# A change to a kernel

A Trainium2 kernel in raw Bass. Each change is traced through the code before it is run; then its result is given, and at the end why.

## The inputs

From the reference program:

~~~python
D_MODEL = 1024
BATCH = 1
SEQ = 256
DEPTH = 4
CHUNK = 64
N_MIXERS = 3
EPS = 1e-6
D_FF = 4 * D_MODEL
MEM_LEN = 256
X_HEADS = 4
X_HEAD_DIM = 256
X_WIDTH = X_HEADS * X_HEAD_DIM
SSM_D_INNER = 2 * D_MODEL
SSM_HEAD_DIM = 64
SSM_HEADS = SSM_D_INNER // SSM_HEAD_DIM
SSM_GROUPS = 8
SSM_HPG = SSM_HEADS // SSM_GROUPS
SSM_STATE = 128
SSM_CONV = 4
SSM_BC = SSM_GROUPS * SSM_STATE
SSM_CONV_DIM = SSM_D_INNER + 2 * SSM_BC
SSM_IN = SSM_D_INNER + SSM_CONV_DIM + SSM_HEADS + X_WIDTH
DIFF_HEADS = 8
DIFF_HEAD_DIM = 64
DIFF_V_DIM = 2 * DIFF_HEAD_DIM
DIFF_QK = DIFF_HEADS * 2 * DIFF_HEAD_DIM
DIFF_WIDTH = DIFF_HEADS * DIFF_V_DIM
DIFF_IN = 2 * DIFF_QK + DIFF_WIDTH + X_WIDTH
Q_BLOCK = 128
SGU_BLOCK = 128
SGU_GROUPS = 8
SGU_WIDTH = D_MODEL
SGU_GROUP_DIM = SGU_WIDTH // SGU_GROUPS
SGU_IN = 2 * SGU_WIDTH + X_WIDTH
N_SSM = (DEPTH + 2) // 3
N_DIFF = (DEPTH + 1) // 3
N_SGU = DEPTH // 3
kernel_name = 'hybrid_streaming_encoder_trunk'
~~~

The reference program's inputs, by name, type and shape:

~~~text
x: float32 [1, 256, 1024]
mem: float32 [1, 256, 1024]
norm_mix: float32 [4, 1024]
norm_ffn: float32 [4, 1024]
mem_norm: float32 [1024]
w_mem_kv: float32 [4, 1024, 2048]
xq_norm: float32 [4, 256]
xk_norm: float32 [4, 256]
w_ff1: float32 [4, 1024, 4096]
w_ff2: float32 [4, 4096, 1024]
w_in_ssm: float32 [2, 1024, 7200]
ssm_conv_w: float32 [2, 4, 4096]
ssm_conv_b: float32 [2, 4096]
ssm_dt_bias: float32 [2, 32]
ssm_a_log: float32 [2, 32]
ssm_d: float32 [2, 32]
ssm_gate_norm: float32 [2, 2048]
w_out_ssm: float32 [2, 3072, 1024]
w_in_diff: float32 [1, 1024, 4096]
diff_q_norm: float32 [1, 64]
diff_k_norm: float32 [1, 64]
diff_lq1: float32 [1, 64]
diff_lk1: float32 [1, 64]
diff_lq2: float32 [1, 64]
diff_lk2: float32 [1, 64]
diff_sub_norm: float32 [1, 128]
w_out_diff: float32 [1, 2048, 1024]
w_in_sgu: float32 [1, 1024, 3072]
sgu_v_norm: float32 [1, 1024]
sgu_w_s: float32 [1, 8, 128, 128]
sgu_b_s: float32 [1, 8, 128]
w_out_sgu: float32 [1, 2048, 1024]
~~~

## The kernel

This version passes the check below. Parts that the changes do not touch are left out, as marked.

~~~python
import math
from contextlib import ExitStack
import numpy as np
import concourse.bass as bass
from concourse import mybir
F32 = mybir.dt.float32
F32R = mybir.dt.float32r
I32 = mybir.dt.int32
ALU = mybir.AluOpType
ACT = mybir.ActivationFunctionType
AX = mybir.AxisListType
P = 128
D, SEQ, DEPTH, DFF = 1024, 256, 4, 4096
MEM = 256
TT = SEQ // P
XH, XD = 4, 256
DIN, SH, SG, SHD, SN, TAPS = 2048, 32, 8, 64, 128, 4
HPG = SH // SG
GW = DIN // SG
BC = SG * SN
XBC = DIN + 2 * BC
# ... lines 22 to 25 left out
UK = 2
UNIT = UK * COLS
RING = 4
AHEAD = 4
KIND = [i % 3 for i in range(DEPTH)]
SSM, DIFF, SGU = 0, 1, 2
# ... lines 32 to 35 left out
PC = {}
# ... lines 37 to 39 left out
    PC[_name] = _n
# ... lines 41 to 44 left out
CN = {"ident": 0, "upto": 128, "after": 256, "dist": 384, "sgu_mask": 384 + 384}
NCN = CN["sgu_mask"] + 128
# ... lines 47 to 58 left out
        self.banks, self.readers = banks, (act, dve)
        self.done = self.act = self.dve = 0
        self.before = []
# ... lines 62 to 71 left out
        self.done = plan.n_jobs
# ... lines 73 to 80 left out
class Plan:
    def __init__(self):
        self.steps, self.units, self.release = [], [], []
        self.n_jobs = self.n_act = self.n_dve = self.n_used = 0
        self.last, self.pair, self.misc = {}, 1, (4, 5, 6, 7)
        self.misc_at = 0
        self.threads, self.parts, self.n = [], {}, {}
# ... lines 88 to 90 left out
    def count(self, what):
        self.n[what] = self.n.get(what, 0) + 1
        return self.n[what]
    def step(self, kind, **kw):
        kw["kind"] = kind
        kw.setdefault("w", len(self.units))
        self.steps.append(kw)
        self.n[kind, "placed"] = self.n.get((kind, "placed"), 0) + 1
        a, d, p = COST.get(kind, (0, 0, 0))
        self.work(a, d, p)
        return kw
# ... lines 102 to 109 left out
        banks = (2 * self.pair, 2 * self.pair + 1)
        self.until(lambda: all(b not in self.last or self.last[b].is_read() for b in banks))
        return Job(self, banks, act, dve)
    def misc_job(self, act, dve, read=True):
        for _ in range(len(self.misc)):
            self.misc_at += 1
            bank = self.misc[self.misc_at % len(self.misc)]
            if bank not in self.last or self.last[bank].is_read():
                break
        job = Job(self, (bank,), act, dve)
        job.finish(self)
        if read:
            job.read_act(self)
            job.read_dve(self)
        return job
# ... lines 125 to 155 left out
    def unit(self, form, src, weight, job, first, last, part, at=None, nf=0, then=None):
# ... lines 157 to 161 left out
        else:
            self.n_used += 1
            self.release.append(("used", self.n_used))
        on = self.low_part_on(u)
        self.lo_on.append(on)
# ... lines 167 to 173 stand in the diff
    def block(self, form, src, weight, col, job, then):
        for n in range(4):
            self.unit(form, src, (weight, n * UK, col), job, n == 0, n == 3, self.parts[src][n], ((2 * n, 2 * n + 1),) * 2,
                      then=then if n == 3 else None)
    def evac(self, job, evac, **kw):
# ... lines 179 to 181 left out
    def turn(self, src, m, dst, hi, lo, gain, ready):
        job = self.misc_job(True, True)
        self.step("turn", src=src, m=m, dst=dst, hi=hi, lo=lo, gain=gain, ready=ready, job=job)
        return job
    def sum_squares(self, src, nb, x_dve=0):
        self.step("ssq", src=src, nb=nb, n=self.count("ssq"), x_dve=x_dve, rms=self.n.get("rms", 0), rms_ffn=self.n.get("rms_ffn", 0))
    def rms(self, what):
        n = self.count("rms")
        self.step("rms", what=what, n=n, ssq=self.n["ssq"])
        return n
# ... lines 192 to 211 stand in the diff
            yield 2
            for m in range(2):
                tj = self.misc_job(True, False)
                self.step("nt_turn", m=m, nt=job.dve, dst=dst, tile=tile + 2 * m, gain=gain, job=tj)
            self.ready[dst, tile // 4] = tj.act
# ... lines 217 to 223 stand in the diff
        return job
    def key(self, i, n):
        self.normed("mem", ("w_mem_kv", i), n * COLS, 2, ("m", self.r_m), "kT", n, ("xk", i))
    def value(self, i, n):
        self.v_act[n] = self.plain("nat", "mem", ("w_mem_kv", i), (2 + n) * COLS, "v", nb=n, r=("m", self.r_m))
# ... lines 229 to 236 left out
        job = self.misc_job(True, True, read=False)
# ... lines 238 to 253 left out
        job = self.misc_job(True, True)
        self.step("x_out", n=n, h=h, pT=pT.act, v=self.v_act[h // 2].act, job=job)
        self.parts["cross", h] = job
    def cross(self, i, spacing):
        for h in range(XH):
            while ("kT", h // 2) not in self.ready or ("qT", h // 2) not in self.ready:
                yield 1
            self.spawn(self.head(i, h))
# ... lines 262 to 278 stand in the diff
            kind, l = KIND[i], count[KIND[i]]
            count[kind] += 1
            self.ready, self.v_act = {}, {}
            (self.ssm, self.diff, self.sgu)[kind](i, l)
            self.ffn(i)
        assert not self.threads
    def x_norm(self, i):
        for nb in range(2):
            self.sum_squares("x", nb, self.x_halves[nb])
        r = self.rms("x")
        n = self.count("xn")
# ... lines 290 to 295 stand in the diff
                yield 1
    def accumulators(self):
        a = Job(self, (2 * self.pair ^ 2, (2 * self.pair ^ 2) + 1), False, True)
        b = Job(self, (2 * self.pair, 2 * self.pair + 1), False, True)
# ... lines 300 to 348 left out
            self.unit("nat", "act", (name, tile, nb * COLS), job, n == 0, last, self.parts[key], at, then=then)
        last = len(order) - 2
# ... lines 351 to 358 left out
    def ffn(self, i):
# ... lines 360 to 374 left out
        def unit(b, k, job, nb, last, then):
            t0 = (4 * b + k) % 24
            self.unit("nat", "act", (("w_ff2", i), 4 * b + k, nb * COLS), job, b == 0 and k == 0, last, None, ((t0, t0 + 1),) * 2,
                      nf=i * nblk + b + 1, then=then)
# ... lines 379 to 392 left out
        assert not self.threads
        what, gain = "store", None
        if i + 1 < DEPTH:
            what, gain = ("scale", i + 1) if KIND[i + 1] == SSM else ("turn", ("norm_mix", 8 * (i + 1)))
# ... lines 397 to 404 stand in the diff
        if i == 0:
            self.step("lam_dot")
        self.until(lambda: len(self.parts["hT"]) == 4)
        self.shared = True
        job = self.misc_job(False, True, read=False)
        job.done = 0
        self.n_jobs -= 1
        self.unit("dt", "hT", ("dt", l, 0), job, True, True, self.parts["hT"][3], then=lambda: self.spawn(self.dt_chain(i, l, job)))
        conv, xs_act, z_act = {}, {}, {}
        self.decay_act = None
        def silu(job, ft):
# ... lines 416 to 422 left out
            if ft < 16:
                yield 1, "xs_turn"
                jobs = [self.misc_job(True, False) for _ in range(TT)]
# ... lines 426 to 441 left out
        def groups():
            yield from prepare(0, 0)
            for g in range(SG):
                n = l * SG + g
                yield 1, "ssd_a"
# ... lines 447 to 456 stand in the diff
                yield 1, "ssd_m"
                self.step("ssd_m", g=g, n=n, jobs=jobs, decay=self.decay_act)
                yield 2, "ssd_b"
                bn = jobs["B"].act
                jobs = {q: self.misc_job(q == "H", q != "H") for q in ("H", ("Y", 0), ("Y", 1))}
                self.step("ssd_b", g=g, n=n, bn=bn, jobs=jobs)
                yield 1, "ssd_o"
                while g // 2 not in z_act:
                    yield 1
                self.step("ssd_o", g=g, n=n, h_act=jobs["H"].act, z_act=z_act[g // 2], job=self.misc_job(False, True))
                self.spawn(square(g), 1)
# ... lines 468 to 482 left out
        for what, k in (("bc", 16), ("bc", 24), ("xs", 0), ("z", 0), ("xs", 1), ("bc", 20), ("z", 1), ("bc", 28), ("q", 0), ("xs", 2), ("z", 2),
                        ("xs", 3), ("q", 1), ("z", 3), ("v", 0), ("v", 1)):
# ... lines 485 to 511 left out
        job = self.misc_job(True, False)
# ... lines 513 to 544 left out
        def heads():
            for h in range(DH):
                while ("dq", h // 4) not in self.ready or ("dk", h // 4) not in self.ready or h // 4 not in dv_act:
                    yield 1
                self.spawn(one(h))
                yield 4
# ... lines 551 to 626 left out
def bass_trunk(nc, A, out):
    plan = Plan()
    steps, NU = plan.steps, len(plan.units)
    ctx = ExitStack()
    with ctx:
        at = [-(-nc.sbuf_base // 64) * 64]
        def sb(name, shape, dt=F32, offset=None):
            size = -(-int(np.prod(shape[1:])) * (2 if dt == mybir.dt.bfloat16 else 4) // 32) * 32
            if offset is None:
                offset = at[0]
                at[0] += size
            return nc.alloc_sbuf_tensor_at(name, shape, dt, offset=offset)
# ... lines 639 to 642 left out
        hT = (sb("hT_hi", [P, 8, SEQ], F32R), sb("hT_lo", [P, 8, SEQ], F32R))
# ... lines 644 to 647 left out
        memT = (sb("memT_hi", [P, 8, MEM], F32R), sb("memT_lo", [P, 8, MEM], F32R))
        kT = sb("kT", [P, 8, MEM])
        v = sb("v", [P, TT, D])
        raw = sb("raw", [P, RING, UNIT])
        w_hi_t = sb("w_hi_t", [P, RING, UNIT], F32R)
        w_lo_t = sb("w_lo_t", [P, RING, UNIT], F32R)
        mix = sb("mix", [P, TT, DIN])
        qT = sb("qT", [P, 8, SEQ])
        consts = sb("consts_sb", [P, NCN])
# ... lines 657 to 663 stand in the diff
        o_s2 = here()
        at[0] += 8192
        xdt = sb("xdt", [P, 2, TT, GW])
        xw = sb("xw", [P, GW])
        hst = xw
        Bn = sb("Bn", [P, P])
        cbm = sb("cbm", [P, TT, P])
# ... lines 671 to 673 left out
        bcT = sb("bcT", [P, 16, SEQ], F32, o_act)
# ... lines 675 to 681 left out
        mv_hi = sb("mv_hi", [P, TT, HPG * P], F32R, o_s2)
        mv_lo = [sb("mv_lo0", [P, HPG * P], F32R, o_act + 22 * SEQ * 4), sb("mv_lo1", [P, HPG * P], F32R, o_act + (24 + 22) * SEQ * 4)]
        E = sb("E", [P, TT, HPG * P], F32, o_s2 + 4096)
# ... lines 685 to 688 left out
        sgain = sb("sgain", [P, D], F32, o_s2)
        o_free = o_rw + RW["lq1"] * 4
        after_r = sb("after_r", [P, P], F32R, o_free)
        adt_hi = sb("adt_hi", [P, 2 * SH], F32R, o_free + P * 4)
        adt_lo = sb("adt_lo", [P, 2 * SH], F32, o_free + P * 4 + 2 * SH * 4)
# ... lines 694 to 703 stand in the diff
        dnb, dsm, drs = stat(8), stat(8), stat(8)
        ssy, r_y = stat(16), stat(16)
        gq8, gx16, gsub, lam, lam2 = stat(1), stat(8), stat(1), stat(2), stat(1)
        expa, decay = stat(32), stat(64)
        dts = [xdt[:, 0, k // 4, 64 * (k % 4):64 * (k % 4) + 64] for k in range(8)]
# ... lines 709 to 712 left out
        ps = ctx.enter_context(nc.psum_tensor("ps", [P, 8, 512], F32))
        def sem(name):
            return ctx.enter_context(nc.semaphore(name))
# ... lines 716 to 718 left out
        job_done, act_free, dve_free = sem("job_done"), sem("act_free"), sem("dve_free")
        ident_in, gain_in, pc_in, consts_in, rows_in, x_in, stored = [sem(n) for n in ("ident_in", "gain_in", "pc_in", "consts_in", "rows_in", "x_in", "stored")]
        mem_in = [sem(f"mem_in{m}") for m in range(4)]
# ... lines 722 to 724 left out
        sumsq, r_new, r_ffn_new, xn_new = sem("sumsq"), sem("r_new"), sem("r_ffn_new"), sem("xn_new")
        red_new, rn_new, pool_chain = sem("red_new"), sem("rn_new"), sem("pool_chain")
        conv_in, conv_out = sem("conv_in"), sem("conv_out")
        dt_abs, dt_exp, adt_new = sem("dt_abs"), sem("dt_exp"), sem("adt_new")
        mv_new, m_new, xdt_new, xw_new, yg_new, yg_sq = [sem(n) for n in ("mv_new", "m_new", "xdt_new", "xw_new", "yg_new", "yg_sq")]
# ... lines 730 to 733 left out
        ready_sems = {"mem_in0": mem_in[0], "mem_in1": mem_in[1], "mem_in2": mem_in[2], "mem_in3": mem_in[3], "xn_new": xn_new, "mix_new": mix_new, "dve_free": dve_free}
        ident = consts[:, CN["ident"]:CN["ident"] + P]
        upto = consts[:, CN["upto"]:CN["upto"] + P]
        after = consts[:, CN["after"]:CN["after"] + P]
        dist = consts[:, CN["dist"]:CN["dist"] + 384]
        sgu_mask = consts[:, CN["sgu_mask"]:CN["sgu_mask"] + P]
        def col(name, k=0):
# ... lines 741 to 746 stand in the diff
            g = step["gain"]
            if g is None:
                return None
            if g[0] == "dsub":
# ... lines 751 to 761 left out
        block = ctx.enter_context(nc.Block())
        @block.sync
        def _(sp):
            half = D // 2
            m_in = A["mem"].rearrange("a (t p) d -> p (a t) d", p=P)
            x_rows = A["x"].rearrange("a (t p) d -> p (a t) d", p=P)
            def mem_part(m):
                c = slice(m * 2 * P, (m + 1) * 2 * P)
# ... lines 770 to 785 stand in the diff
            sp.dma_start(pc[:, g.stop:NPC], A["percol"][:, g.stop:NPC]).then_inc(pc_in, 16)
            sp.dma_start(rw[:, :], A["rows"].partition_broadcast(P)).then_inc(rows_in, 16)
            sp.dma_start(consts[:, P:], A["consts"][:, P:]).then_inc(consts_in, 16)
            for u in range(RING, NU):
                sp.wait_ge(w_lo[plan.lo_on[u - RING]], plan.lo_n[u - RING])
                weights(u)
            x_out = out.rearrange("a (t p) d -> p (a t) d", p=P)
            sp.wait_ge(dve_free, plan.x_halves[0])
            sp.dma_start(x_out[:, :, 0:half], x[:, :, 0:half]).then_inc(stored, 16)
            for t in range(TT):
                sp.wait_ge(tail_added, t + 1)
                sp.dma_start(x_out[:, t, half:D], x[:, t, half:D]).then_inc(stored, 16)
            sp.wait_ge(stored, 48)
        @block.gpsimd
        def _(pool):
            links = [0]
            low = [0]
            def link(ins):
                links[0] += 1
                ins.then_inc(pool_chain, 1)
                pool.wait_ge(pool_chain, links[0])
            def rsqrt(y, total, width):
                n = total.shape[-1]
                m, b = ta[:, 0:n], tb[:, 0:n]
                link(pool.tensor_scalar(m, total, 1.0 / width, EPS, ALU.mult, ALU.add))
                link(pool.tensor_scalar(y.bitcast(I32), m.bitcast(I32), -0.5, RSQRT_SEED, ALU.mult, ALU.add))
                for k in range(3):
                    link(pool.tensor_tensor(b, m, y, ALU.mult))
                    link(pool.tensor_tensor(b, b, y, ALU.mult))
                    link(pool.tensor_scalar(b, b, -0.5, 1.5, ALU.mult, ALU.add))
                    ins = pool.tensor_tensor(y, y, b, ALU.mult)
                    if k < 2:
                        link(ins)
                return ins
            def over(a, groups, width):
                return a.unsqueeze(2).to_broadcast([P, groups, width])
            def heads(a, n=HPG):
                return a.rearrange("p (h c) -> p h c", h=n)
# ... lines 824 to 833 left out
            for s in steps:
                k = s["kind"]
                lo_to(s["w"] + AHEAD if k == "mm" else s["w"] + AHEAD - 1)
                if k == "rms":
# ... lines 838 to 850 stand in the diff
                    if g == 0:
                        pool.wait_ge(consts_in, 16)
                        pool.wait_ge(rows_in, 16)
                        pool.wait_ge(setup_done, 2)
# ... lines 855 to 859 left out
                    else:
                        pool.wait_ge(job_done, s["done"])
# ... lines 862 to 866 left out
                    ins.then_inc(mv_new, 1)
# ... lines 868 to 876 left out
                elif k == "group_r":
                    pool.wait_ge({"yg_sq": yg_sq, "act_free": act_free, "sg_red": sg_red}[s["squares"][0]], s["squares"][1])
                    a, n = s["first"], s["count"]
                    rsqrt(r_y[:, a:a + n], ssy[:, a:a + n], {SSM: GW, DIFF: 2 * DHD, SGU: SGW}[s["what"]]).then_inc(gr_new, 1)
            lo_to(NU)
        @block.tensor
        def _(pe):
            def banks_free(job):
                for b in job.before:
                    if b.act:
                        pe.wait_ge(act_free, b.act)
                    if b.dve:
                        pe.wait_ge(dve_free, b.dve)
# ... lines 890 to 893 left out
            for s in steps:
# ... lines 895 to 937 left out
                elif k == "turn":
# ... lines 939 to 941 left out
                    for f in range(2):
                        for t in range(TT):
                            mm = pe.transpose(ps[:, b, f * SEQ + t * P:f * SEQ + (t + 1) * P], src[:, t, (2 * m + f) * P:(2 * m + f + 1) * P], ident)
                    mm.then_inc(job_done, 1)
                elif k == "nt_turn":
                    banks_free(s["job"])
                    pe.wait_ge(dve_free, s["nt"])
                    m, b = s["m"], s["job"].banks[0]
                    for f in range(2):
                        for t in range(TT):
                            mm = pe.transpose(ps[:, b, f * SEQ + t * P:f * SEQ + (t + 1) * P], nt[:, t, (2 * m + f) * P:(2 * m + f + 1) * P], ident)
                    mm.then_inc(job_done, 1)
                elif k == "dt_turn":
                    banks_free(s["job"])
                    pe.wait_ge(dve_free, s["dtT"])
                    for t in range(TT):
                        mm = pe.transpose(ps[:, s["job"].banks[0], t * SH:(t + 1) * SH], dtT[0:SH, t * P:(t + 1) * P], ident[0:SH, 0:SH])
                    mm.then_inc(job_done, 1)
                elif k == "decay":
# ... lines 961 to 965 left out
                    pe.matmul(ps[:, b, SH:2 * SH], upto, adt[:, SH:2 * SH], start=True, stop=True).then_inc(job_done, 1)
                elif k == "xs_turn":
                    pe.wait_ge(conv_out, s["conv"])
                    for t, job in enumerate(s["jobs"]):
                        banks_free(job)
                        for f in range(4):
                            mm = pe.transpose(ps[:, job.banks[0], f * P:(f + 1) * P], xsT[:, f, t * P:(t + 1) * P], ident)
# ... lines 973 to 992 stand in the diff
                    pe.wait_ge(xw_new, n + 1)
                    pe.wait_ge(act_free, s["bn"])
                    pe.matmul(ps[:, jobs["H"].banks[0], 0:GW], Bn[:, :], xw[:, :], start=True, stop=True).then_inc(job_done, 1)
                    for b in range(TT):
                        job = jobs["Y", b]
                        banks_free(job)
                        pe.wait_ge(m_new, 2 * n + b + 1)
                        for h in range(HPG):
                            c0 = h * P - (h % 2) * SHD
                            mm = pe.matmul(ps[:, job.banks[0], c0:c0 + P], E[:, b, h * P:(h + 1) * P],
                                           xdt[:, g % 2, b, (h // 2) * P:(h // 2 + 1) * P], start=True, stop=True, skip_group_check=True)
                        mm.then_inc(job_done, 1)
                elif k == "ssd_o":
# ... lines 1006 to 1008 left out
                    pe.matmul(ps[:, job.banks[0], 0:GW], bcT[:, 8 + g, P:2 * P], hst[:, :], start=True, stop=True).then_inc(job_done, 1)
                elif k == "d_score":
                    h = s["h"]
                    pe.wait_ge(act_free, s["qk"])
                    for m, job in enumerate(s["jobs"]):
# ... lines 1014 to 1016 left out
                        pe.matmul(ps[:, job.banks[0], P:P + SEQ], dqT[r, h, P:2 * P], dkT[r, h, :], start=True, stop=True,
                                  skip_group_check=True).then_inc(job_done, 1)
                elif k == "d_turn":
# ... lines 1020 to 1025 left out
                    pe.transpose(ps[:, b, 2 * P:3 * P], a[:, 2 * P:3 * P], ident).then_inc(job_done, 1)
# ... lines 1027 to 1054 left out
                elif k == "x_turn":
# ... lines 1056 to 1062 left out
                    mm.then_inc(job_done, 1)
                elif k == "x_out":
# ... lines 1065 to 1068 left out
                    for c in range(2):
                        for mt in range(2):
                            e0 = s["h"] * XD + c * P
                            mm = pe.matmul(ps[:, s["job"].banks[0], c * SEQ:(c + 1) * SEQ], v[:, mt, e0:e0 + P],
                                           pT[:, mt * SEQ:(mt + 1) * SEQ], start=mt == 0, stop=mt == 1, skip_group_check=True)
                    mm.then_inc(job_done, 1)
        @block.scalar
        def _(act):
            links = [0]
            cast = [0]
            def link(ins):
                links[0] += 1
                ins.then_inc(act_chain, 1)
                act.wait_ge(act_chain, links[0])
            def cast_to(n):
                while cast[0] < min(n, NU):
# ... lines 1085 to 1089 left out
                        act.wait_ge(w_lo[plan.lo_on[u - RING]], plan.lo_n[u - RING])
                    act.activation(w_hi_t[:, u % RING, :], raw[:, u % RING, :], ACT.Copy).then_inc(w_hi, 1)
                    cast[0] += 1
            def scale_of(s):
                if not s["r"]:
# ... lines 1095 to 1100 stand in the diff
            act.wait_ge(act_chain, links[0])
            act.wait_ge(gain_in, 16)
            for s in steps:
                k = s["kind"]
                cast_to(s["w"] + AHEAD if k == "mm" else s["w"] + AHEAD - 1)
                if k == "setup":
                    act.wait_ge(pc_in, 32)
                elif k == "sgu_load":
                    act.wait_ge(ff_lo, s["nf"])
                    act.dma_start(wsT[:, :, :], A["sgu_wT"]).then_inc(sg_in, 16)
                    act.dma_start(sgain[:, :], A["sgu_gain"].partition_broadcast(P)).then_inc(sg_in, 16)
                elif k == "lam":
                    act.wait_ge(setup_done, 2)
                    act.activation(lam, lam, ACT.Exp).then_inc(expa_done, 1)
                elif k == "expa":
                    act.wait_ge(rows_in, 16)
                    act.activation(expa[:, :], rw[:, RW["a_log"] + SH * s["l"]:RW["a_log"] + SH * (s["l"] + 1)], ACT.Exp).then_inc(expa_done, 1)
                elif k == "ssq":
                    sums = ss_mem if s["src"] == "mem" else ss_x
                    if s["src"] == "mem":
                        act.wait_ge(mem_in[2 * s["nb"]], 16)
                        act.wait_ge(mem_in[2 * s["nb"] + 1], 16)
                    else:
                        act.wait_ge(x_in, 16)
                        if s["rms"] > 1:
                            act.wait_ge(r_new, s["rms"])
                        act.wait_ge(r_ffn_new, s["rms_ffn"])
                        if s["x_dve"]:
                            act.wait_ge(dve_free, s["x_dve"])
# ... lines 1130 to 1136 left out
                elif k == "turn":
                    job, hi, g = s["job"], T[s["dst"]][0], gains(s)
                    b = job.banks[0]
                    act.wait_ge(job_done, job.done)
# ... lines 1141 to 1143 left out
                elif k == "nt_turn":
                    dst = {"kT": kT, "qT": qT, "dq": dqT, "dk": dkT}[s["dst"]]
                    act.wait_ge(job_done, s["job"].done)
                    if s["dst"] == "qT":
                        i = s["gain"][1]
                        for f in range(2):
                            ins = act.activation(dst[:, s["tile"] + f, :], ps[:, s["job"].banks[0], f * SEQ:(f + 1) * SEQ], ACT.Copy,
                                                 scale=gx16[:, 2 * i + f:2 * i + f + 1])
                    else:
                        ins = act.activation(dst[:, s["tile"]:s["tile"] + 2, :].rearrange("p a b -> p (a b)"), ps[:, s["job"].banks[0], :], ACT.Copy,
                                             scale=gq8 if s["dst"] == "dq" else 1.0)
# ... lines 1155 to 1170 stand in the diff
                    c = slice(s["nb"] * COLS, (s["nb"] + 1) * COLS)
                    dst = {"v": v, "dv": dv, "z": mix, "gelu": mix}[e]
                    f = {"v": ACT.Copy, "dv": ACT.Copy, "z": ACT.Silu, "gelu": ACT.Gelu}[e]
                    scale = scale_of(s) if e != "z" else lambda t: 1.0
                    act.wait_ge(job_done, job.done)
# ... lines 1176 to 1178 left out
                elif k == "conv":
                    job, h = s["job"], s["half"]
                    dst = xsT if s["ft"] < 16 else bcT[:, s["ft"] - 16:s["ft"] - 12, :]
                    act.wait_ge(job_done, job.done)
# ... lines 1183 to 1187 left out
                elif k == "silu":
                    dst = xsT[:, :, :] if s["ft"] < 16 else bcT[:, s["ft"] - 16:s["ft"] - 12, :]
                    act.wait_ge(dve_free, s["dve"])
                    act.activation(dst, dst, ACT.Silu).then_inc(conv_out, 1)
                elif k == "dt_turn":
                    act.wait_ge(dt_abs, s["n"])
                    act.activation(dts[1], dts[0], ACT.Exp, scale=-1.0).then_inc(dt_exp, 1)
                elif k == "decay":
                    act.wait_ge(job_done, s["job"].done)
                    act.activation(decay[:, :], ps[:, s["job"].banks[0], 0:2 * SH], ACT.Exp).then_inc(act_free, 1)
                elif k == "xs_turn":
                    for t, job in enumerate(s["jobs"]):
# ... lines 1200 to 1211 stand in the diff
                    act.activation(hst[:, :], ps[:, job.banks[0], 0:GW], ACT.Copy).then_inc(act_free, 1)
                elif k == "yg_square":
                    act.wait_ge(yg_new, s["n"] + 1)
                    for t in range(TT):
                        ins = act.activation(junk[:, 0:GW], mix[:, t, s["g"] * GW:(s["g"] + 1) * GW], ACT.Square,
# ... lines 1217 to 1236 left out
                elif k == "d_turn":
                    act.wait_ge(job_done, s["job"].done)
                    act.activation(daT[:, :], ps[:, s["job"].banks[0], 0:384], ACT.Copy).then_inc(act_free, 1)
                elif k == "d_av":
                    h, job = s["h"], s["job"]
                    act.wait_ge(job_done, job.done)
# ... lines 1243 to 1287 left out
        def _(dve):
            links = [0]
            def link(ins):
                links[0] += 1
                ins.then_inc(dve_chain, 1)
                dve.wait_ge(dve_chain, links[0])
            def over(a, groups, width):
                return a.unsqueeze(2).to_broadcast([P, groups, width])
            def heads(a, n=HPG):
                return a.rearrange("p (h c) -> p h c", h=n)
# ... lines 1298 to 1307 left out
            for s in steps:
# ... lines 1309 to 1365 left out
                elif k == "conv":
# ... lines 1367 to 1379 left out
                    if h:
                        ins.then_inc(dve_free, 1)
                elif k == "dt":
                    dve.wait_ge(job_done, s["job"].done)
                    dve.tensor_copy(dtT[0:SH, :], ps[0:SH, s["job"].banks[0], 0:SEQ]).then_inc(dve_free, 1)
                elif k == "dt_turn":
                    dve.wait_ge(rows_in, 16)
                    dve.wait_ge(job_done, s["job"].done)
                    raw_dt, acc, big = dts[0], dts[5], dts[6]
                    bias = rw[:, RW["dt_bias"] + SH * s["l"]:RW["dt_bias"] + SH * (s["l"] + 1)].unsqueeze(1).to_broadcast([P, TT, SH])
                    dve.tensor_tensor(heads(acc, TT), heads(ps[:, s["job"].banks[0], 0:2 * SH], TT), bias, ALU.add).then_inc(dve_free, 1)
                    dve.wait_ge(dve_free, s["job"].dve)
                    link(dve.tensor_scalar(big, acc, 0.0, None, ALU.max))
                    dve.scalar_tensor_tensor(out=raw_dt, in0=acc, scalar=-1.0, in1=acc, op0=ALU.mult, op1=ALU.max).then_inc(dt_abs, 1)
                elif k == "dt_soft":
# ... lines 1395 to 1403 left out
                    link(dve.scalar_tensor_tensor(out=acc, in0=acc, scalar=1.0, in1=z, op0=ALU.add, op1=ALU.mult))
                    link(dve.scalar_tensor_tensor(out=dt_v, in0=acc, scalar=2.0, in1=big, op0=ALU.mult, op1=ALU.add))
                    dve.wait_ge(expa_done, s["expa"])
                    ea = expa[:, :].unsqueeze(1).to_broadcast([P, TT, SH])
                    dve.scalar_tensor_tensor(out=heads(adt, TT), in0=heads(dt_v, TT), scalar=-1.0, in1=ea, op0=ALU.mult, op1=ALU.mult)\
# ... lines 1409 to 1418 stand in the diff
                    dve.wait_ge(xdt_new, s["n"] + 1)
# ... lines 1420 to 1426 stand in the diff
                            .then_inc(m_new, 1)
                elif k == "ssd_b":
                    g, jobs = s["g"], s["jobs"]
                    for b in range(TT):
                        c = xs[:, b, g * GW:(g + 1) * GW]
                        job = jobs["Y", b]
                        dve.wait_ge(job_done, job.done)
                        y = ps[:, job.banks[0], :].rearrange("p (h c) -> p h c", h=HPG)[:, :, 0:SHD]
                        dve.tensor_tensor(heads(c), y, heads(c), ALU.add).then_inc(dve_free, 1)
                        dve.wait_ge(dve_free, job.dve)
                elif k == "ssd_o":
                    g, job = s["g"], s["job"]
                    dve.wait_ge(job_done, job.done)
                    dve.tensor_tensor(heads(yo[:, :]), heads(ps[:, job.banks[0], 0:GW]),
                                      over(decay[:, SH + HPG * g:SH + HPG * (g + 1)], HPG, SHD), ALU.mult).then_inc(dve_free, 1)
                    dve.wait_ge(dve_free, job.dve)
# ... lines 1443 to 1516 left out
                    dve.tensor_reduce(xnb[:, q:q + 2], ps[:, s["job"].banks[0], :].rearrange("p (t m) -> p t m", t=TT), AX.X, ALU.max,
                                      negate=True).then_inc(dve_free, 1)
# ... lines 1519 to 1532 left out
                    dve.tensor_tensor(act_lo[:, t0:t0 + 2, :].rearrange("p a b -> p (a b)"), ps[:, s["job"].banks[0], :],
                                      act_hi[:, t0:t0 + 2, :].rearrange("p a b -> p (a b)").bitcast(F32), ALU.subtract).then_inc(dve_free, 1)
# ... lines 1535 to 1544 left out
                    dve.tensor_tensor(act_lo[:, t0:t0 + 4, :].rearrange("p a b -> p (a b)"), rf[s["nf"] % 2][:, :],
                                      act_hi[:, t0:t0 + 4, :].rearrange("p a b -> p (a b)").bitcast(F32), ALU.subtract).then_inc(ff_lo, 1)
# ... lines 1547 to 1576 left out
    at = CN["dist"]
# ... lines 1578 to 1587 left out
    units = Plan().units
# ... lines 1589 to 1595 left out
    percol = np.concatenate(
        [columns(a[n]) for n in ("norm_mix", "norm_ffn", "mem_norm", "xq_norm", "xk_norm", "ssm_conv_w", "ssm_conv_b", "ssm_gate_norm")]
        + [columns(np.concatenate([a[n], a[n]], axis=1)) for n in ("diff_q_norm", "diff_k_norm")]
        + [columns(a["diff_sub_norm"]), columns(a["sgu_b_s"])], axis=1)
# ... lines 1600 to 1611 left out
~~~

## The check

Each version is built for the chip and then run in the instruction-level simulator with its race detector on. The run must end, and the outputs must be finite and agree with the reference within bounds. A version can fail by a data race, a semaphore race, a deadlock, NaN or inf, wrong values, a read of memory that it has not written, or a refusal by the build. The simulator fills memory that was never written with NaN and refuses most reads of bytes that still belong to an earlier tile.

## Change 1, to the kernel above

~~~diff
--- before.py
+++ after.py
@@ -167,7 +167,8 @@
         self.n_lo[on] += 1
         self.lo_n.append(self.n_lo[on])
         self.work(1.06, 1.23 * on, 2.88 if form == "feat" else 2.72)
-        self.step("mm", w=u, u=u, form=form, src=src, job=job, first=first, last=last, part=part, at=at, nf=nf)
+        w = {0: 1 - AHEAD, 1: 2 - AHEAD, 2: 3 - AHEAD, 3: 2}.get(u, u)
+        self.step("mm", w=w, u=u, form=form, src=src, job=job, first=first, last=last, part=part, at=at, nf=nf)
         if then:
             then()
         self.tick()
@@ -192,20 +193,26 @@
     def rms_ffn(self):
         n = self.count("rms_ffn")
         self.step("rms_ffn", n=n, ssq=self.n["ssq"])
+    def first_key(self, job):
+        for nb in range(2):
+            self.sum_squares("mem", nb)
+            self.steps[-1]["w"] = 3
+        assert self.rms("mem") == self.r_m
+        self.row_norm(job, 2, ("m", self.r_m), "kT", 0, ("xk", 0))
     def row_norm(self, job, groups, r, dst, tile, gain):
         while self.turning in self.threads:
             self.turning[0] = 0
             self.advance(self.turning, early=True)
         job.read_act(self)
-        self.step("norm_sq", job=job, groups=groups, r=r)
+        self.step("norm_sq", job=job, groups=groups)
         def rest():
             n = self.count("norm_r")
             if groups != 2:
                 self.step("norm_red", job=job, groups=groups, n=self.count("norm_red"))
-                self.step("norm_r", job=job, groups=groups, n=n, red=self.n["norm_red"])
+                self.step("norm_r", job=job, groups=groups, n=n, r=r, red=self.n["norm_red"])
                 yield 3
             else:
-                self.step("norm_r", job=job, groups=groups, n=n, red=0)
+                self.step("norm_r", job=job, groups=groups, n=n, r=r, red=0)
                 yield 2
             job.read_dve(self)
             self.step("norm_mul", job=job, groups=groups, r=r, n=n)
@@ -217,7 +224,8 @@
         self.turning = self.spawn(rest())
     def normed(self, src, weight, col, groups, r, dst, n, gain):
         job = self.stream_job(True, True)
-        self.block("nat", src, weight, col, job, lambda: self.row_norm(job, groups, r, dst, 4 * n, gain))
+        first = not self.units
+        self.block("nat", src, weight, col, job, lambda: self.first_key(job) if first else self.row_norm(job, groups, r, dst, 4 * n, gain))
     def plain(self, form, src, weight, col, evac, **kw):
         job = self.stream_job(True, False)
         self.block(form, src, weight, col, job, lambda: self.evac(job, evac, **kw))
@@ -262,17 +270,25 @@
             yield spacing
     def build(self):
         self.turning, self.ready, self.v_act, self.x_halves = None, {}, {}, (0, 0)
-        self.parts["mem"] = []
-        for m in range(4):
-            self.parts["mem"].append(self.turn("mem", m, "memT", (2 * m, 2 * m + 1), (2 * m, 2 * m + 1), ("mem_norm", 2 * m), (f"mem_in{m}", 16)))
-            self.steps[-1]["w"] = m - AHEAD + 1
-        self.step("setup")
-        for nb in range(2):
-            self.sum_squares("mem", nb)
-        self.r_m = self.rms("mem")
+        self.parts["mem"], self.parts["hT"] = [], []
         def start():
+            for m in range(4):
+                self.parts["mem"].append(self.turn("mem", m, "memT", (2 * m, 2 * m + 1), (2 * m, 2 * m + 1), ("mem_norm", 2 * m), (f"mem_in{m}", 16)))
+                self.steps[-1]["w"] = m - AHEAD + 1
+                if m < 3:
+                    yield 1
+            for nb in range(2):
+                self.sum_squares("x", nb)
+                self.steps[-1]["w"] = 1
+            r = self.rms("x")
+            yield 1
+            self.step("setup")
+            yield 1
+            n = self.count("xn")
+            self.step("xn", n=n, rms=r)
             yield 2
-            yield from self.x_norm(0)
+            yield from self.x_turns(0, n)
+        self.r_m = 2
         self.spawn(start())
         count = {SSM: 0, DIFF: 0, SGU: 0}
         for i in range(DEPTH):
@@ -290,6 +306,8 @@
         yield 2
         self.step("xn", n=n, rms=r)
         yield 2
+        yield from self.x_turns(i, n)
+    def x_turns(self, i, n):
         for m in range(4):
             self.parts["hT"].append(self.turn("xn", m, "hT", (2 * m, 2 * m + 1), (2 * m, 2 * m + 1), ("norm_mix", 8 * i + 2 * m), ("xn_new", n)))
             if m % 2:
@@ -397,8 +415,6 @@
         self.into_x(acc[0], acc[1], (lambda *s: unit(nblk - 1, 0, *s), lambda *s: unit(nblk - 1, 2, *s)), what, gain, True)
     def ssm(self, i, l):
         w = ("w_in_ssm", l)
-        if i == 0:
-            self.parts["hT"] = []
         self.key(i, 0)
         self.key(i, 1)
         self.step("expa", l=l, n=self.count("expa"))
@@ -447,10 +463,10 @@
                 while g not in ready or 16 + g // 4 * 4 not in conv or 24 + g // 4 * 4 not in conv:
                     yield 1
                 jobs = {}
-                for b in range(TT):
-                    jobs["S", b] = self.misc_job(True, False)
-                    jobs["C", b] = self.misc_job(False, True)
+                jobs["S", 0] = self.misc_job(True, False)
+                jobs["C"] = self.misc_job(False, True)
                 jobs["B"] = self.misc_job(True, False)
+                jobs["S", 1] = self.misc_job(True, False)
                 self.step("ssd_a", g=g, l=l, n=n, conv=max(conv[16 + g // 4 * 4], conv[24 + g // 4 * 4]), jobs=jobs)
                 if g + 1 < SG:
                     self.spawn(prepare(g + 1, jobs["S", 1].done), 1)
@@ -657,7 +673,7 @@
         pc = sb("percol_sb", [P, NPC])
         o_rw = here()
         rw = sb("rows_sb", [P, NRW])
-        st = sb("stats", [P, 268])
+        st = sb("stats", [P, 272])
         nt = sb("nt", [P, TT, COLS])
         o_s1 = here()
         at[0] += 4096
@@ -694,10 +710,10 @@
         cur = [0]
         def stat(n):
             cur[0] += n
-            assert cur[0] <= 268
+            assert cur[0] <= 272
             return st[:, cur[0] - n:cur[0]]
         ss_mem, ss_x, ss, ss_f = stat(4), stat(4), stat(2), stat(2)
-        r_m, r_x, r_ff = stat(2), stat(2), stat(2)
+        r_m, r_x, r_ff, r_m2, r_x2 = stat(2), stat(2), stat(2), stat(2), stat(2)
         ta, tb = stat(16), stat(16)
         ssn, r_nt = stat(16), stat(16)
         xnb, xsum, xrs = stat(4), stat(4), stat(2)
@@ -741,6 +757,7 @@
             return pc[:, PC[name] + k:PC[name] + k + 1]
         def src_view(name):
             return {"mem": mix[:, :, D:2 * D], "xn": mix[:, :, 0:D], "x": x[:, :, :], "mix": mix[:, :, :]}[name]
+        mem_cols = slice(PC["mem_norm"], PC["mem_norm"] + 8)
         T = {"memT": memT, "hT": hT, "act": actT}
         R = {"m": r_m, "x": r_x}
         def gains(step):
@@ -770,16 +787,11 @@
                 sp.dma_start(mix[:, :, D + c.start:D + c.stop], m_in[:, :, c]).then_inc(mem_in[m], 16)
             def weights(u):
                 sp.dma_start(raw[:, u % RING, :], A["wstream"][u]).then_inc(raw_in[u % RING], 16)
-            g = slice(PC["mem_norm"], PC["mem_norm"] + 8)
-            mem_part(0)
-            sp.dma_start(consts[:, 0:P], A["consts"][:, 0:P]).then_inc(ident_in, 16)
-            sp.dma_start(pc[:, g], A["percol"][:, g]).then_inc(gain_in, 16)
-            weights(0)
-            mem_part(1)
-            weights(1)
-            mem_part(2)
+            g = mem_cols
+            for m in range(3):
+                mem_part(m)
+                weights(m)
             mem_part(3)
-            weights(2)
             sp.dma_start(x[:, :, :], x_rows).then_inc(x_in, 16)
             weights(3)
             sp.dma_start(pc[:, 0:g.start], A["percol"][:, 0:g.start]).then_inc(pc_in, 16)
@@ -838,13 +850,20 @@
                     pool.wait_ge(sumsq, s["ssq"])
                     parts = (ss_mem if s["what"] == "mem" else ss_x).rearrange("p (t n) -> p t n", t=TT)
                     link(pool.tensor_tensor(ss, parts[:, :, 0], parts[:, :, 1], ALU.add))
-                    rsqrt({"mem": r_m, "x": r_x}[s["what"]], ss, D).then_inc(r_new, 1)
+                    y, y2 = {"mem": (r_m, r_m2), "x": (r_x, r_x2)}[s["what"]]
+                    rsqrt(y, ss, D).then_inc(r_new, 1)
+                    pool.wait_ge(r_new, s["n"])
+                    link(pool.tensor_tensor(y2, y, y, ALU.mult))
                 elif k == "norm_r":
                     n = TT * s["groups"] if s["groups"] != 2 else 4
                     if s["red"]:
                         pool.wait_ge(red_new, s["red"])
                     else:
                         pool.wait_ge(act_free, s["job"].act)
+                    if s["r"]:
+                        y2 = {"m": r_m2, "x": r_x2}[s["r"][0]]
+                        total = heads(ssn[:, 0:n], TT)
+                        link(pool.tensor_tensor(total, total, over(y2, TT, n // TT), ALU.mult))
                     rsqrt(r_nt[:, 0:n], ssn[:, 0:n], COLS // s["groups"]).then_inc(rn_new, 1)
                 elif k == "ssd_prep":
                     g = s["g"]
@@ -973,20 +992,24 @@
                         mm.then_inc(job_done, 1)
                 elif k == "ssd_a":
                     g, n = s["g"], s["n"]
-                    for b in range(TT):
-                        job = s["jobs"]["S", b]
+                    jobs = s["jobs"]
+                    def decays(b):
+                        job = jobs["S", b]
                         banks_free(job)
-                        pe.wait_ge(mv_new, n + 1)
-                        pe.matmul(ps[:, job.banks[0], :], after_r[:, :], mv_hi[:, b, :], start=True, stop=False)
-                        pe.matmul(ps[:, job.banks[0], :], after_r[:, :], mv_lo[b][:, :], start=False, stop=True).then_inc(job_done, 1)
-                        job = s["jobs"]["C", b]
-                        banks_free(job)
-                        pe.wait_ge(conv_out, s["conv"])
-                        tok = slice(b * P, (b + 1) * P)
-                        pe.matmul(ps[:, job.banks[0], 0:P], bcT[:, g, tok], bcT[:, 8 + g, tok], start=True, stop=True).then_inc(job_done, 1)
-                    job = s["jobs"]["B"]
-                    banks_free(job)
-                    pe.transpose(ps[:, job.banks[0], 0:P], bcT[:, g, 0:P], ident).then_inc(job_done, 1)
+                        o = ps[:, job.banks[0], :]
+                        pe.matmul(o, after_r[:, :], mv_hi[:, b, :], start=True, stop=False)
+                        pe.matmul(o, after_r[:, :], mv_lo[b][:, :], start=False, stop=True).then_inc(job_done, 1)
+                    pe.wait_ge(mv_new, n + 1)
+                    decays(0)
+                    banks_free(jobs["C"])
+                    pe.wait_ge(conv_out, s["conv"])
+                    for t in range(TT):
+                        tok = slice(t * P, (t + 1) * P)
+                        mm = pe.matmul(ps[:, jobs["C"].banks[0], tok], bcT[:, g, tok], bcT[:, 8 + g, tok], start=True, stop=True, skip_group_check=True)
+                    mm.then_inc(job_done, 1)
+                    banks_free(jobs["B"])
+                    pe.transpose(ps[:, jobs["B"].banks[0], 0:P], bcT[:, g, 0:P], ident).then_inc(job_done, 1)
+                    decays(1)
                 elif k == "ssd_b":
                     g, n, jobs = s["g"], s["n"], s["jobs"]
                     banks_free(jobs["H"])
@@ -1095,6 +1118,8 @@
                     return lambda t: 1.0
                 act.wait_ge(r_new, s["r"][1])
                 return lambda t: R[s["r"][0]][:, t:t + 1]
+            act.dma_start(consts[:, 0:P], A["consts"][:, 0:P]).then_inc(ident_in, 16)
+            act.dma_start(pc[:, mem_cols], A["percol"][:, mem_cols]).then_inc(gain_in, 16)
             act.wait_ge(ident_in, 16)
             act.activation(junk[:, 0:P], ident, ACT.Copy).then_inc(act_chain, 1)
             links[0] += 1
@@ -1155,16 +1180,15 @@
                     ins.then_inc(act_free, 1)
                 elif k == "norm_sq":
                     job = s["job"]
-                    scale = scale_of(s)
                     act.wait_ge(job_done, job.done)
                     for t in range(TT):
                         if s["groups"] == 2:
                             for q in range(2):
                                 c = slice(q * SEQ, (q + 1) * SEQ)
-                                ins = act.activation(nt[:, t, c], ps[:, job.banks[t], c], ACT.Square, scale=scale(t),
+                                ins = act.activation(nt[:, t, c], ps[:, job.banks[t], c], ACT.Square,
                                                      accum_out=ssn[:, 2 * t + q:2 * t + q + 1])
                         else:
-                            ins = act.activation(nt[:, t, :], ps[:, job.banks[t], :], ACT.Square, scale=scale(t))
+                            ins = act.activation(nt[:, t, :], ps[:, job.banks[t], :], ACT.Square)
                     ins.then_inc(act_free, 1)
                 elif k == "evac":
                     job, e = s["job"], s["evac"]
@@ -1200,12 +1224,13 @@
                         act.wait_ge(job_done, job.done)
                         act.activation(xs[:, t, s["k"] * COLS:(s["k"] + 1) * COLS], ps[:, job.banks[0], :], ACT.Copy).then_inc(act_free, 1)
                 elif k == "ssd_a":
-                    for b in range(TT):
-                        job = s["jobs"]["S", b]
-                        act.wait_ge(job_done, job.done)
-                        act.activation(E[:, b, :], ps[:, job.banks[0], :], ACT.Exp).then_inc(act_free, 1)
-                    act.wait_ge(job_done, s["jobs"]["B"].done)
-                    act.activation(Bn[:, :], ps[:, s["jobs"]["B"].banks[0], 0:P], ACT.Copy).then_inc(act_free, 1)
+                    jobs = s["jobs"]
+                    act.wait_ge(job_done, jobs["S", 0].done)
+                    act.activation(E[:, 0, :], ps[:, jobs["S", 0].banks[0], :], ACT.Exp).then_inc(act_free, 1)
+                    act.wait_ge(job_done, jobs["B"].done)
+                    act.activation(Bn[:, :], ps[:, jobs["B"].banks[0], 0:P], ACT.Copy).then_inc(act_free, 1)
+                    act.wait_ge(job_done, jobs["S", 1].done)
+                    act.activation(E[:, 1, :], ps[:, jobs["S", 1].banks[0], :], ACT.Exp).then_inc(act_free, 1)
                 elif k == "ssd_b":
                     job = s["jobs"]["H"]
                     act.wait_ge(job_done, job.done)
@@ -1409,10 +1434,10 @@
                         .then_inc(adt_new, 1)
                     dve.wait_ge(adt_new, s["n"])
                 elif k == "ssd_a":
-                    for b in range(TT):
-                        jc = s["jobs"]["C", b]
-                        dve.wait_ge(job_done, jc.done)
-                        dve.tensor_tensor(cbm[:, b, :], ps[:, jc.banks[0], 0:P], upto, ALU.mult).then_inc(dve_free, 1)
+                    jc = s["jobs"]["C"]
+                    dve.wait_ge(job_done, jc.done)
+                    dve.tensor_tensor(cbm[:, :, :], ps[:, jc.banks[0], 0:2 * P].rearrange("p (t c) -> p t c", t=TT),
+                                      upto.unsqueeze(1).to_broadcast([P, TT, P]), ALU.mult).then_inc(dve_free, 1)
                 elif k == "ssd_m":
                     g = s["g"]
                     dve.wait_ge(act_free, s["decay"])
@@ -1420,7 +1445,7 @@
                     dve.tensor_tensor(heads(xw[:, :]), heads(xdt[:, g % 2, 0, :]), over(decay[:, HPG * g:HPG * (g + 1)], HPG, SHD), ALU.mult)\
                         .then_inc(xw_new, 1)
                     for b in range(TT):
-                        jc, js = s["jobs"]["C", b], s["jobs"]["S", b]
+                        jc, js = s["jobs"]["C"], s["jobs"]["S", b]
                         dve.wait_ge(dve_free, jc.dve)
                         dve.wait_ge(act_free, js.act)
                         dve.tensor_tensor(heads(E[:, b, :]), heads(E[:, b, :]), cbm[:, b, :].unsqueeze(1).to_broadcast([P, HPG, P]), ALU.mult)\
~~~

### Trace

1. The hunks, in order.
- `unit`: `w` remapped for units 0 to 3; steers `cast_to` and `lo_to`.
- `first_key` new: mem squares and rms after the first block; `r` moves from "norm_sq" to "norm_r".
- `normed`: the first block calls `first_key`.
- `build`: mem turns move into thread `start`; x rms comes first; `self.r_m = 2`.
- `x_turns` split from `x_norm`; the `parts["hT"]` reset moves to `build`.
- "ssd_a" jobs: S0, C, B, S1, four misc banks instead of five jobs.
- `st` 268 to 272 columns; `r_m2`, `r_x2`; `mem_cols`.
- Sync DMA order changes; ident and gain loads move to the ScalarE queue.
- Pool: `y2 = y*y`; `ssn` scaled in place in "norm_r".
- PE, ScalarE, VectorE "ssd_a" rewritten; "norm_sq" loses `scale_of`.

2. Start order. `block` reads `self.parts[src][n]` for n = 0 to 3. `spawn` and `tick` are left out. With one turn per tick, turn 0 is placed at the spawn, unit 0, turn 1, unit 1, turn 2, unit 2, turn 3 with the x squares and x rms, then unit 3. That matches `self.r_m = 2`: `rms("x")` takes count 1, and `first_key`, called by `then` of unit 3, takes count 2, so `assert self.rms("mem") == self.r_m` holds.

3. Cast counts, AHEAD = 4, RING = 4. Non-"mm" steps cast to `w + 3`, "mm" steps to `w + 4`.
- turn m: w = m - 3, `cast_to(m)`: 0, 1, 2, 3.
- unit 0: w = -3, 1; unit 1: 2; unit 2: 3; unit 3: w = 2, 6.
- x squares: w = 1, 4; mem squares: w = 3, 6.
Is every unit cast before its matmul step? Unit u needs u + 1 casts, and gets 1, 2, 3, 6. Casts 4 and 5 reuse slots 0 and 1 behind the `w_lo` wait; units 0 and 1 precede them in every stream and need only turns 0 and 1, so no cycle forms. Pool's `lo_to` uses the same formula. Sync issues `weights(0..3)` and `x` with no wait before them.

4. Moved DMAs. `act.dma_start` of `consts[:, 0:P]` and `pc[:, mem_cols]` increments `ident_in` and `gain_in` by 16; `act.wait_ge(ident_in, 16)` and `act.wait_ge(gain_in, 16)` follow. Sync writes `pc[:, 0:g.start]`, `pc[:, g.stop:NPC]` and `consts[:, P:]`, disjoint columns. ScalarE already issues DMAs in "sgu_load", and these are plain fp32 copies.

5. Scratch `ss`, `ta`, `tb`. Both rms steps run on Pool. The new `pool.wait_ge(r_new, s["n"])` follows the last `rsqrt` instruction, so `y` is complete before `y*y`, and `link` completes `y2` before later Pool work. `r_new` is incremented in the printed lines by this step alone, 1 then 2. "norm_r" for the first key follows the mem rms in the step list, so `r_m2` is written before it is read. `r_x2` is written in every x rms, the first at count 1.

6. The "ssq" waits. For x: `x_in`, `r_new` only when `s["rms"] > 1`, `r_ffn_new`, and `dve_free` when `s["x_dve"]` is set. The first x squares have rms = 0. The next x squares see rms = 2 or more and wait `r_new >= rms`, which covers Pool's read of `ss_x`. `ss_mem` is written once. The mem squares at the later point read `mix[:, :, D:2*D]` on ScalarE during layer 0's first block, while "xn" occupies `mix[:, :, 0:D]`; the z evacuations into `mix` come blocks later on ScalarE. Lines 1130 to 1136 are left out.

7. Arithmetic of the norm. Old: sum of (r·p)² by `scale=scale(t)`. New: sum of p², times r². Layout: `ssn[:, 2*t+q]`, and `heads(ssn[:, 0:4], 2)` gives [P, 2, 2] with t outer; `over(y2, 2, 2)` broadcasts `y2[:, t]` along q. For other group counts n = 2·groups, the view is [P, 2, groups] and `ssn` has 16 columns; the "norm_red" writer is left out. The in-place multiply waits on `red_new` or `act_free` first and is linked before `rsqrt`. The operands are SBUF fp32, legal for GpSimd.

8. A wait went with `scale = scale_of(s)`: `act.wait_ge(r_new, s["r"][1])`. "norm_sq" no longer reads `R`, so ScalarE needs none there. Does "norm_mul" on VectorE lose its order against `r_m`? Its lines are left out; `rn_new` is incremented by Pool after the rms in Pool's linked chain, so a wait on `rn_new` covers `r_m` too. The "evac" step keeps its own `scale_of(s)`.

9. Can the next "norm_sq" overwrite `ssn` while Pool now writes it? `row_norm` first drains `self.turning`, which places "nt_turn"; ScalarE waits there on `job_done`, PE on `dve_free` of "norm_mul", and that follows "norm_r". The chain that protected Pool's reads of `ssn` protects the write, since the write precedes `rsqrt`.

10. "ssd_a" counts. `misc_job` assigns `done` in creation order: S0 = j+1, C = j+2, B = j+3, S1 = j+4. PE increments `job_done` at `decays(0)`, the last C matmul, the B transpose, `decays(1)`: the same order. ScalarE increments `act_free` for S0, B, S1, the creation order of the ScalarE-read jobs. VectorE increments `dve_free` once, for C. The four jobs rotate over banks 4 to 7, each behind `banks_free`.

11. Two C matmuls in one bank: columns 0:128 and 128:256, both `start=True, stop=True`. The Trainium skill, "PSUM — Partial Sum Buffer", states that the first-matmul flag clears bits, not data, so t = 0 survives t = 1, and that matmuls complete in program order, so the increment on the last covers both. VectorE reads `0:2*P` after `job_done >= jc.done`, one PSUM input, `upto` broadcast to [P, 2, 128]; `cbm[:, t, :]` receives the old values. "ssd_m" waits `dve_free >= jc.dve` for both b.

12. Write-after-read on `E` and `Bn` across groups. ScalarE writes `E[:, 0]` of group g+1 after S0, which PE issues after its Y matmuls of group g read `E`; PE completion order covers it, as for `E[:, 1]` after S1 and `Bn` after B against the H matmul. Those Y matmuls waited `m_new`, which covers VectorE's in-place update of `E` and its reads of `cbm` before C of group g+1.

13. `prepare(g + 1, jobs["S", 1].done)`: S1 is still the last reader of `mv_hi` and `mv_lo`, now j+4; Pool's `pool.wait_ge(job_done, s["done"])` covers S0 as well. `pe.wait_ge(mv_new, n + 1)` precedes both `decays` calls, and `conv_out` precedes both readers of `bcT`.

14. Space: `st` grows from 1072 to 1088 bytes; both round up to 1088 at 32 bytes, so no offset moves. Columns add 2 + 2 against a limit raised by 4.

15. Weighing. No certain fault appears in the printed lines. The riskiest new access is Pool's in-place scaling of `ssn` by `r_m2`, closed by `pool.wait_ge(r_new, s["n"])`, the two `link` calls and the `act_free` wait before it. The residual risk lies in the later mem squares, the moved "setup" step and the thread timing, whose lines are left out. The version is expected to pass.

Verdict before the run: it passes the check (chance of passing: 72 in 100).

### Result

The version passed the check.

## Why change 1 passed

A near version failed with a data race:

~~~text
PsumBankConflict: PSUM bank conflict (core 0): Activation READ(ps) and the earlier DVE READ(ps) both use PSUM bank 7, partitions 0-31, and nothing orders them: the earlier instruction is DVE instruction #114 and engine Activation is only synchronized with DVE instructions through #110.
Prior Instruction I-19782 : DVE TensorTensor wait:S[job_done]>=25 out=[dt.float32@cbm_71_set:[[256, 128], [1, 256]]] in=[dt.float32@ps_set+3584:[[4096, 128], [1, 256]], dt.float32@consts_sb_63_set+128:[[896, 128], [0, 2], [1, 128]]] op=AluOpType.mult  update:S[dve_free]++1
[cut]
~~~

From that version to this one (the hunks that bear on the fault; 2 others are left out):

~~~diff
--- before.py
+++ after.py
@@ -465,5 +465,6 @@
                 jobs = {}
                 jobs["S", 0] = self.misc_job(True, False)
-                jobs["CB"] = self.misc_job(True, True)
+                jobs["C"] = self.misc_job(False, True)
+                jobs["B"] = self.misc_job(True, False)
                 jobs["S", 1] = self.misc_job(True, False)
                 self.step("ssd_a", g=g, l=l, n=n, conv=max(conv[16 + g // 4 * 4], conv[24 + g // 4 * 4]), jobs=jobs)
@@ -1001,11 +1002,12 @@
                     pe.wait_ge(mv_new, n + 1)
                     decays(0)
-                    banks_free(jobs["CB"])
+                    banks_free(jobs["C"])
                     pe.wait_ge(conv_out, s["conv"])
-                    b = jobs["CB"].banks[0]
                     for t in range(TT):
                         tok = slice(t * P, (t + 1) * P)
-                        pe.matmul(ps[:, b, tok], bcT[:, g, tok], bcT[:, 8 + g, tok], start=True, stop=True, skip_group_check=True)
-                    pe.transpose(ps[:, b, 2 * P:3 * P], bcT[:, g, 0:P], ident).then_inc(job_done, 1)
+                        mm = pe.matmul(ps[:, jobs["C"].banks[0], tok], bcT[:, g, tok], bcT[:, 8 + g, tok], start=True, stop=True, skip_group_check=True)
+                    mm.then_inc(job_done, 1)
+                    banks_free(jobs["B"])
+                    pe.transpose(ps[:, jobs["B"].banks[0], 0:P], bcT[:, g, 0:P], ident).then_inc(job_done, 1)
                     decays(1)
                 elif k == "ssd_b":
@@ -1226,6 +1228,6 @@
                     act.wait_ge(job_done, jobs["S", 0].done)
                     act.activation(E[:, 0, :], ps[:, jobs["S", 0].banks[0], :], ACT.Exp).then_inc(act_free, 1)
-                    act.wait_ge(job_done, jobs["CB"].done)
-                    act.activation(Bn[:, :], ps[:, jobs["CB"].banks[0], 2 * P:3 * P], ACT.Copy).then_inc(act_free, 1)
+                    act.wait_ge(job_done, jobs["B"].done)
+                    act.activation(Bn[:, :], ps[:, jobs["B"].banks[0], 0:P], ACT.Copy).then_inc(act_free, 1)
                     act.wait_ge(job_done, jobs["S", 1].done)
                     act.activation(E[:, 1, :], ps[:, jobs["S", 1].banks[0], :], ACT.Exp).then_inc(act_free, 1)
@@ -1433,5 +1435,5 @@
                     dve.wait_ge(adt_new, s["n"])
                 elif k == "ssd_a":
-                    jc = s["jobs"]["CB"]
+                    jc = s["jobs"]["C"]
                     dve.wait_ge(job_done, jc.done)
                     dve.tensor_tensor(cbm[:, :, :], ps[:, jc.banks[0], 0:2 * P].rearrange("p (t c) -> p t c", t=TT),
~~~

The most fragile place is PSUM in "ssd_a", where two engines evacuate results. The rule comes from the Trainium skill, "PSUM — Partial Sum Buffer": two engines on one bank × quadrant at once collide, reads against reads included, even on disjoint columns. The message agrees.

The near version had one job, `jobs["CB"] = self.misc_job(True, True)`. VectorE read `ps[:, jc.banks[0], 0:2 * P]` into `cbm`; this is I-19782, at `ps_set+3584` = 7 × 512, bank 7. ScalarE's read, which the cut message does not print, is likely the copy of `2 * P:3 * P` into `Bn`. Both engines waited on the same `job_done` count, and nothing ordered them against each other.

This version has `jobs["C"] = self.misc_job(False, True)` and `jobs["B"] = self.misc_job(True, False)`. Each call advances `misc_at` and skips banks whose last job is still unread, so C and B normally take different banks. Each job has one reading engine, and `banks_free` holds PE until the bank's earlier readers finish, which orders two jobs even if they meet on one bank.

`misc_job(True, True)` still stands in `turn` and before the "x_out" step, and with `read=False` before the "x_score" step. In "x_out" VectorE apparently subtracts `act_hi`, likely after a wait on ScalarE that also separates the two reads; that wait is left out, as are VectorE's lines for "turn".

The two `start=True` matmuls sharing C's bank are safe because the flag clears bits, not data. Behaviour on the chip: not run.

The trace in hindsight. Step 10 decided it: four jobs, each behind `banks_free`, with C read by VectorE and S0, B, S1 by ScalarE. It never stated the rule against two readers on one bank, and step 15 ranked the scaling of `ssn` as riskiest, whereas the near failure lay in the "ssd_a" banks.

Step 2 guessed one turn per tick. Steps 6, 7, 8 and 9 rested on left-out lines: the squares, "norm_red" and "norm_mul". Step 3 omitted the x rms step, whose default `w` also drives `cast_to` and `lo_to`. The pass settles the thread timing, the moved "setup" step and the later mem squares, for the simulator alone.

To carry over. When a change packs several PE results into one PSUM bank, list the engines that read that bank. ScalarE and VectorE need separate banks or quadrants, or a wait between them, even for reads of disjoint columns.
